# Two-block hybrid-attention network with gated FFNs and seven-product down projections

A Trainium2 kernel in Tile, and a series of changes to it. Each change is traced through the code, then its result is given.

The kernel queues its matrix multiplications as jobs, and `run` walks them as units: a plain job is one unit, and a pair job is seven units, one per entry of `PRODS`. Raw weights arrive by DMA into two `"raw"` slots. They are cut ahead of use into high and low parts in six `"w"` slots, so that TensorE can form nearly fp32 products from three passes. A pair job computes a two-by-two block product with seven multiplications: `left_sums` forms the weight sums, `seven` the activation sums, and `pair_steps` multiplies and adds the results into two tiles of `self.h`. PSUM is shared out among the tags `"mm"`, `"s"` and `"t"` with two slots each, and most SBUF tiles share the 64 slots of tag `"g"`. Tile derives the semaphores from the tile accesses, and `self.pin` keeps chosen instructions in program order.

## The inputs

The reference program's inputs, by name, type and shape:

~~~text
x: float32 [1, 512, 1024]
meta_tokens: float32 [16, 1024]
attn_norm: float32 [2, 1024]
w_in: float32 [2, 1024, 3096]
w_alpha_up: float32 [2, 16, 256]
b_alpha: float32 [2, 256]
b_forget: float32 [2, 8]
gla_norm: float32 [2, 512]
fox_norm: float32 [2, 512]
w_out: float32 [2, 1024, 1024]
ffn_norm: float32 [2, 1024]
w_up: float32 [2, 1024, 5632]
conv_w: float32 [2, 3, 5632]
conv_b: float32 [2, 5632]
w_down: float32 [2, 2816, 1024]
final_norm: float32 [1024]
meta_tokens_2: float32 [16, 1024]
norm_mix_g_2: float32 [1, 1024]
w_in_2: float32 [1, 1024, 8776]
w_attn_out_2: float32 [1, 1024, 1024]
conv_w_2: float32 [1, 3, 1024]
w_conv_out_2: float32 [1, 1024, 1024]
w_out_2: float32 [1, 1024, 1024]
norm_ffn_g_2: float32 [1, 1024]
w_gate_2: float32 [1, 1024, 2816]
w_up_2: float32 [1, 1024, 2816]
w_down_2: float32 [1, 2816, 1024]
norm_final_g_2: float32 [1024]
~~~

## The kernel

This version passes the check below. Parts that the changes do not touch are left out, as marked.

~~~python
from collections import deque
from contextlib import ExitStack
import concourse.bass as bass
import concourse.tile as tile
from concourse import mybir
from concourse._compat import with_exitstack
F32 = mybir.dt.float32
F32R = mybir.dt.float32r
BF16 = mybir.dt.bfloat16
AF = mybir.ActivationFunctionType
ALU = mybir.AluOpType
AX = mybir.AxisListType
META = 16
SEQ = 512
L = META + SEQ
D = 1024
KT = D // 128
NF = 22
EPS = 1e-6
NEG = -3.0e38
MARK = -3.4e38
SENT = 3.3e38
BLK = [(0, META)] + [(META + 128 * j, 128) for j in range(4)]
HALF = 272
FULL = [(0, 264), (264, 264)]
TAIL = [(12, 258), (270, 258)]
SEQT = [(META, SEQ)]
DEPTH = 2
IDX_SCALE = (8 ** -0.5) * (64 ** -0.5)
ATT_SCALE = 128 ** -0.5
THIRDS = [list(range(0, 8)), list(range(8, 16)), list(range(16, 22))]
WTILES = 6
PRODS = {1: ("a11", "b11"), 2: ("a12", "b21"), 6: ("s2", "t2"), 5: ("s1", "t1"), 4: ("a22", "t4"),
         7: ("s3", "t3"), 3: ("s4", "b22")}
class Net:
    def __init__(self, ctx, tc, a):
        self.tc, self.nc, self.a = tc, tc.nc, a
        pool = lambda name, bufs, **kw: ctx.enter_context(tc.tile_pool(name=name, bufs=bufs, **kw))
        self.const = pool("const", 1)
        self.slots = pool("slots", 64)
        self.opool = pool("opool", 3)
        self.rawp = pool("rawp", 2)
        self.wp = pool("wp", WTILES)
        self.small = pool("small", 12)
        self.mid = pool("mid", 3)
        self.meta = pool("meta", 1)
        self.psm = pool("psm", 2, space=bass.MemoryType.PSUM)
        self.pss = pool("pss", 2, space=bass.MemoryType.PSUM)
        self.pst = pool("pst", 2, space=bass.MemoryType.PSUM)
        self.uid = 0
        self.jobs = []
        self.queue = deque()
        self.pipe = []
        self.rate = 1.0
    def n(self, s):
        self.uid += 1
        return f"{s}{self.uid}"
    def pin(self, ins):
        return self.tc.keep_in_program_order(ins)
    def G(self, dt=F32):
        return self.slots.tile([128, L], dt, tag="g", name=self.n("g"))
    def S(self, w=16):
        return self.small.tile([128, 16], F32, tag="sm", name=self.n("sm"))
    def M(self):
        return self.mid.tile([128, 128], F32, tag="md", name=self.n("md"))
    def PS(self, kind="ps"):
        return self.pss.tile([128, 512], F32, tag="s", name=self.n(kind))
    def PT(self, kind="pt"):
        return self.pst.tile([128, 512], F32, tag="t", name=self.n(kind))
    def constants(self):
        nc, c = self.nc, self.const
        it = self.mid.tile([128, 128], mybir.dt.int32, tag="md", name="it")
# ... lines 73 to 75 left out
        self.ident = c.tile([128, 128], F32, name="ident")
        nc.vector.tensor_scalar(self.ident, df, 0.0, None, op0=ALU.is_equal)
        self.identb = c.tile([128, 128], BF16, name="identb")
        nc.vector.tensor_copy(self.identb, self.ident)
        self.fmask = c.tile([128, 128], F32, name="fmask")
        nc.vector.tensor_scalar(self.fmask, df, 0.0, NEG, op0=ALU.is_gt, op1=ALU.mult)
        self.maskb = c.tile([128, 128], BF16, name="maskb")
        nc.vector.tensor_scalar(self.maskb, df, 0.0, -1.0e30, op0=ALU.is_gt, op1=ALU.mult)
        self.ones = c.tile([128, 128], F32, name="ones")
        nc.vector.memset(self.ones, 1.0)
        self.mhalf = c.tile([128, 16], F32, name="mhalf")
        nc.vector.memset(self.mhalf, -0.5)
        self.sel = c.tile([72, 8, 128], BF16, name="sel")
# ... lines 89 to 93 left out
        self.c3 = c.tile([72, L], BF16, name="c3")
        nc.vector.memset(self.c3, 0.0)
        self.bf = c.tile([40, 2], F32, name="bf")
        self.km, self.gvm = c.tile([128, 512], F32, name="km"), c.tile([128, 512], F32, name="gvm")
        nc.gpsimd.memset(self.km, 0.0)
        nc.gpsimd.memset(self.gvm, 0.0)
        self.wa = c.tile([128, 2, 256], F32, name="wa")
        nc.gpsimd.memset(self.wa, 0.0)
        self.fvm, self.fvms, self.dvm = [], [], []
        for x in range(2):
            self.fvm.append(c.tile([128, 128], F32, name=f"fvm{x}"))
            self.fvms.append([c.tile([128, 128], F32R, name=f"fvms{x}{b}") for b in range(2)])
            self.dvm.append(c.tile([128, 128], F32, name=f"dvm{x}"))
            for t in (self.fvm[x], self.fvms[x][0], self.fvms[x][1], self.dvm[x]):
                nc.gpsimd.memset(t.bitcast(F32), 0.0)
    def vectors(self):
# ... lines 110 to 128 left out
        self.cv = self.const.tile([128, pos], F32, name="cv")
        cuts = [0, 16] + list(range(144, pos, 128)) + [pos]
        self.vrows = []
        for t0, t1 in zip(cuts, cuts[1:]):
            st = self.G()
            for k, v in flat.items():
                b = self.vbase[k]
                lo, hi = max(t0, b), min(t1, b + v.shape[0])
                if lo < hi:
                    yield nc.sync.dma_start(st[lo - t0:hi - t0, :128], v[lo - b:hi - b])
            self.vrows.append((t0, t1 - t0, st))
    def vectors_t(self, t0, sz, st):
        ps = self.PT("vectorsT_")
        self.nc.tensor.transpose(ps[:, :sz], st[:sz, :128], self.ident[:sz, :sz])
        self.nc.vector.tensor_copy(self.cv[:, t0:t0 + sz], ps[:, :sz])
    def vectors_rest(self):
        for r in self.vrows[1:]:
            self.vectors_t(*r)
        self.fg = self.const.tile([128, 8], F32, name="fg")
        self.nc.vector.tensor_tensor(self.fg, self.vec("fin", 0, 8), self.vec("mix2", 0, 8), op=ALU.mult)
    def vec(self, k, i, n=1):
        b = self.vbase[k] + i
        return self.cv[:, b:b + n]
    def copy(self, eng, out, in_):
        if eng == "a":
            self.nc.scalar.activation(out, in_, AF.Copy)
        else:
            self.nc.vector.tensor_copy(out, in_)
    def lo_sub(self, out, x, hi, eng=None):
        (eng or self.nc.vector).tensor_tensor(out, x, hi.bitcast(F32), op=ALU.subtract)
    def lo_scaled(self, out, x, g, hi):
        self.nc.vector.scalar_tensor_tensor(out, x, g, hi.bitcast(F32), op0=ALU.mult, op1=ALU.subtract)
    def rsqrt_small(self, out, x, scale, n, rows=128):
        v = self.S()
        self.nc.vector.tensor_scalar(v[:rows, :n], x, scale, EPS, op0=ALU.mult, op1=ALU.add)
        self.nc.gpsimd.tensor_tensor(out, v[:rows, :n], self.mhalf[:rows, :n], op=ALU.pow)
    def hs_of(self, src, gain, lo, t0=0, t1=L, hi=None):
        h = hi[0] if hi else self.G(F32R)
        l = hi[1] if hi else self.G(F32R)
        self.nc.scalar.activation(h[:, t0:t1], src, AF.Copy, scale=gain)
        self.lo_scaled(l[:, t0:t1], src, gain, h[:, t0:t1])
        return h, l
    def sq_acc(self, acc, src, first, scale=1.0, t0=0, t1=L):
        nc = self.nc
        if first:
            nc.scalar.activation(acc[:, t0:t1], src, AF.Square, scale=scale)
            return
        tmp = self.G()
        nc.scalar.activation(tmp[:, t0:t1], src, AF.Square, scale=scale)
        nc.gpsimd.tensor_tensor(acc[:, t0:t1], tmp[:, t0:t1], acc[:, t0:t1], op=ALU.add)
    def token_sums(self, acc):
        ps = self.PT("token_sumsT_")
        for j, (b, _) in enumerate(BLK):
            self.nc.tensor.matmul(ps[:, j:j + 1], lhsT=acc[:, b:b + 128], rhs=self.ones[:, 0:1],
                                  start=True, stop=True)
        return ps
# ... lines 185 to 196 left out
    def norm_r(self, acc):
        ps = self.token_sums(acc)
        r = self.S()
        self.rsqrt_small(r[:, :5], ps[:, :5], 1.0 / D, 5)
        return r
    def norm_at(self, first, sums, spread):
        self.jobs[first].setdefault("at", {}).setdefault(4, []).append(sums)
        self.jobs[first]["defer"] = 2
        self.jobs[first + 1].setdefault("at", {}).setdefault(1, []).append(spread)
    def chunk(self, segs, K, zero=0):
        return dict(segs=segs, K=K, zero=zero, raw=None)
    def job(self, ch, off, rhs, toks, evac, side=()):
        self.jobs.append(dict(ch=ch, off=off, rhs=rhs, toks=toks, evac=evac, side=list(side), w=None))
    def load(self, ch):
        if ch["raw"] is not None:
            return
        raw = self.rawp.tile([128, 8, 256], F32, tag="raw", name=self.n("raw"))
        if ch["zero"]:
            self.nc.vector.memset(raw[:, :, :ch["zero"]], 0.0)
        for src, off in ch["segs"]:
            w = src.shape[-1]
            self.nc.sync.dma_start(raw[:, :ch["K"], off:off + w], src)
        ch["raw"] = raw
    def wtile(self):
        return self.wp.tile([128, 1024], F32R, tag="w", name=self.n("w"))
    def pair_job(self, ch, rhs, t0, n, out):
        self.jobs.append(dict(ch=ch, rhs=rhs, t0=t0, n=n, out=out, side=[], w={}, pair=True))
    def left_sums(self, jb):
        nc, ch = self.nc, jb["ch"]
        self.load(ch)
        n = ch["K"] // 2
        v = ch["raw"][:, :2 * n].rearrange("p (k z) c -> p z k c", z=2)
        a11, a12, a21, a22 = [v[:, z, :, 128 * x:128 * x + 128] for x in range(2) for z in range(2)]
        s1, s2, s4 = [self.G()[:, :128 * n].rearrange("p (k c) -> p k c", k=n) for _ in range(3)]
        nc.vector.tensor_tensor(s1, a21, a22, op=ALU.add)
        self.pin(nc.gpsimd.tensor_tensor(a21, a21, a11, op=ALU.add))
        self.pin(nc.gpsimd.tensor_tensor(s2, a21, a22, op=ALU.add))
        self.pin(nc.gpsimd.tensor_tensor(s4, s2, a12, op=ALU.add))
        jb["left"] = dict(a11=a11, a12=a12, a22=a22, s1=s1, s2=s2, s3=a21, s4=s4)
    def split_product(self, jb, q):
        nc, ch = self.nc, jb["ch"]
        self.load(ch)
        n = ch["K"] // 2
        src = jb["left"][PRODS[q][0]]
        w = self.wtile()
        hi, lo = [w[:, o:o + 128 * n].rearrange("p (k c) -> p k c", k=n) for o in (0, 512)]
        nc.scalar.activation(hi, src, AF.Copy)
        nc.vector.tensor_tensor(lo, src, hi.bitcast(F32), op=ALU.subtract)
        jb["w"][q] = (hi, lo)
    def seven(self, f1, f2, t0, n, eng):
        nc = self.nc
        A, B = slice(t0, t0 + n), slice(t0 + n, t0 + 2 * n)
        t12, t34 = self.G(), self.G()
        eng.tensor_tensor(t12[:, :n], f1[:, B], f1[:, A], op=ALU.subtract)
        eng.tensor_tensor(t12[:, n:2 * n], f2[:, B], t12[:, :n], op=ALU.subtract)
        eng.tensor_tensor(t34[:, n:2 * n], f2[:, A], t12[:, n:2 * n], op=ALU.subtract)
        eng.tensor_tensor(t34[:, :n], f1[:, B], f2[:, B], op=ALU.subtract)
        b1 = self.G(F32R)
        nc.scalar.activation(b1[:, :n], f1[:, A], AF.Copy)
        self.lo_sub(b1[:, n:2 * n], f1[:, A], b1[:, :n])
        X = dict(b11=(b1[:, :n], b1[:, n:2 * n]))
        for names, src in ((("t1", "t2"), t12[:, :2 * n]), (("t3", "t4"), t34[:, :2 * n]),
                           (("b21", "b22"), f2[:, t0:t0 + 2 * n])):
            hi, lo = self.G(F32R), self.G(F32R)
            nc.scalar.activation(hi[:, :2 * n], src, AF.Copy)
            self.lo_sub(lo[:, :2 * n], src, hi[:, :2 * n])
            for x, nm in enumerate(names):
                X[nm] = (hi[:, n * x:n * x + n], lo[:, n * x:n * x + n])
        return X
    def pair_steps(self, jb, prods):
        nc, t0, n = self.nc, jb["t0"], jb["n"]
        rhs = jb["rhs"]()
        A, B = slice(t0, t0 + n), slice(t0 + n, t0 + 2 * n)
        h1, h2 = jb["out"]()
        z = jb.setdefault("z", {})
        for q in prods:
            if q in (1, 4, 6):
                z[q] = self.PS("mmS_")[:, :n]
            elif q in (2, 5):
                t = self.psm.tile([128, 2, 512], F32, tag="mm", name=self.n("mm"))
                z[q], z[{2: 3, 5: 7}[q]] = t[:, 0, :n], t[:, 1, :n]
                if q == 2:
                    z["c"] = t[:, :, :n]
        for k in range(len(rhs)):
            for q in prods:
                hi, lo = jb["w"][q]
                xh, xl = rhs[k][PRODS[q][1]]
                for pi, (w, x) in enumerate(((hi, xh), (hi, xl), (lo, xh))):
                    nc.tensor.matmul(z[q], lhsT=w[:, k, :], rhs=x, start=k == 0 and pi == 0,
# ... lines 286 to 290 left out
                yield
        pin = self.pin
        with self.tc.high_priority(offset=400):
            for q in prods:
                jb["w"].pop(q)
                if q == 1:
                    z["u"], z["v"] = self.G(), self.G()
                    pin(nc.scalar.activation(z["u"][:, :n], z[1], AF.Copy))
                    pin(nc.gpsimd.tensor_tensor(h1[:, A], h1[:, A], z["u"][:, :n], op=ALU.add))
                elif q == 6:
                    pin(nc.vector.tensor_tensor(z["v"][:, :n], z[6], z["u"][:, :n], op=ALU.subtract))
                elif q == 5:
                    pin(nc.vector.tensor_tensor(z["v"][:, n:2 * n], z[5], z["v"][:, :n], op=ALU.add))
                    pin(nc.gpsimd.tensor_tensor(h2[:, t0:t0 + 2 * n], h2[:, t0:t0 + 2 * n], z["v"][:, :2 * n], op=ALU.add))
                    pin(nc.gpsimd.tensor_tensor(h1[:, B], h1[:, B], z["v"][:, n:2 * n], op=ALU.subtract))
                elif q == 7:
                    hv = h2[:, t0:t0 + 2 * n].rearrange("p (a b) -> p a b", a=2)
                    pin(nc.vector.tensor_tensor(hv, z[7].unsqueeze(1).to_broadcast([128, 2, n]), hv, op=ALU.add))
                elif q == 3:
                    hv = h1[:, t0:t0 + 2 * n].rearrange("p (a b) -> p a b", a=2)
                    pin(nc.vector.tensor_tensor(hv, z["c"], hv, op=ALU.add))
                elif q == 4:
                    pin(nc.vector.tensor_tensor(h2[:, A], z[4], h2[:, A], op=ALU.add))
    def split(self, jb, pin=False):
        nc, ch = self.nc, jb["ch"]
        self.load(ch)
        K = ch["K"]
        keep = self.pin if pin else lambda x: x
        if jb.get("packed"):
            w = self.wtile().rearrange("p (k c) -> p k c", k=8)
            keep(nc.scalar.activation(w[:, :K, :64], ch["raw"][:, :K, :64], AF.Copy))
            keep(nc.vector.tensor_tensor(w[:, :K, 64:], ch["raw"][:, :K, :64], w[:, :K, :64].bitcast(F32), op=ALU.subtract))
            jb["w"] = (w, None)
            return
        src = ch["raw"][:, :K, jb["off"]:jb["off"] + 128]
        hi, lo = [self.wtile().rearrange("p (k c) -> p k c", k=8) for _ in range(2)]
        keep(nc.scalar.activation(hi[:, :K], src, AF.Copy))
        keep(nc.vector.tensor_tensor(lo[:, :K], src, hi[:, :K].bitcast(F32), op=ALU.subtract))
        jb["w"] = (hi, lo)
    def push(self, *fns):
        self.queue.extend(fns)
    def push_unit(self, stages):
        self.pipe.insert(0, list(stages))
        for u in self.pipe:
            if u:
                f = u.pop(0)
                if f:
                    self.queue.append(f)
        while self.pipe and not self.pipe[-1]:
            self.pipe.pop()
    def drain_pipe(self):
        while self.pipe:
            for u in self.pipe:
                if u:
                    self.queue.append(u.pop(0) or (lambda: None))
            while self.pipe and not self.pipe[-1]:
                self.pipe.pop()
    def pump(self, n):
        while n > 0 and self.queue:
            self.queue.popleft()()
            n -= 1
    def steps(self, jb):
        nc = self.nc
        ps = self.psm.tile([128, 2, 512], F32, tag="mm", name=self.n("mm"))
        hi, lo = jb["w"]
        rhs = jb["rhs"]()
        order = jb.get("order") or list(range(len(rhs)))
        for ki, k in enumerate(order):
            for f in jb.get("at", {}).get(ki, ()):
                f()
            if self.late and ki == self.late[0]:
# ... lines 362 to 364 left out
            xh, xl = rhs[k]
            passes = [(hi, xh), (hi, xl)] + ([(lo, xh)] if lo is not None else [])
            for pi, (w, x) in enumerate(passes):
                for b, (t, n) in enumerate(jb["toks"]):
# ... lines 369 to 381 left out
                jb["evac"](ps)
    def units(self, jb):
        if not jb.get("pair"):
            return [(jb, None, 1 if jb.get("packed") else 2)]
        return [(jb, [q], 1) for q in PRODS]
    def run(self):
        self.credit, self.late = 0.0, None
        units = [u for jb in self.jobs for u in self.units(jb)]
        chunks = []
        for jb, _, _ in units:
            if not any(c is jb["ch"] for c in chunks):
                chunks.append(jb["ch"])
        left = {id(c): sum(u[0]["ch"] is c for u in units) for c in chunks}
        cut = [2]
        def loads():
            used = sum(left[id(c)] == 0 for c in chunks)
            for c in chunks[:used + 2]:
                self.load(c)
        def cut_to(u):
            jb, g, _ = units[u]
            if g is None:
                self.split(jb)
            else:
                for q in g:
                    self.split_product(jb, q)
            left[id(jb["ch"])] -= 1
            loads()
        sums = {}
        for x, (jb, g, _) in enumerate(units):
            if g and 1 in g:
                sums.setdefault(x - 6 if units[x - 1][1] else x - 2, []).append(jb)
        for u in range(2):
            left[id(units[u][0]["ch"])] -= 1
        u = 0
        while u < len(units):
            g = units[u:u + 2] if u == 0 else units[u:u + 1]
            for jb in sums.get(u, ()):
                self.left_sums(jb)
            if u:
                while cut[0] < len(units) and sum(x[2] for x in units[u:cut[0] + 1]) <= WTILES:
                    cut_to(cut[0])
                    cut[0] += 1
            else:
                loads()
            gens = []
            for jb, prods, _ in g:
                if prods is None or 1 in prods:
                    for s in jb["side"]:
                        s()
                    if jb.get("flush"):
                        self.drain_pipe()
                        self.pump(10 ** 6)
                    self.rate = jb.get("rate", self.rate)
                gens.append(self.steps(jb) if prods is None else self.pair_steps(jb, prods))
            while gens:
                gens = [x for x in gens if next(x, self) is not self]
            u += len(g)
        self.drain_pipe()
        self.pump(10 ** 6)
    @staticmethod
    def v(t, toks):
        t0 = toks[0][0]
        n = sum(c for _, c in toks)
        return t[:, t0:t0 + n].rearrange("p (a b) -> p a b", a=len(toks))
    @staticmethod
    def psv(ps, toks):
        return ps[:, :len(toks), :toks[0][1]]
    def scaled(self, ps, toks, rs, out=None, extra=None):
        out = out if out is not None else self.G()
        if extra is None:
            self.nc.vector.tensor_tensor(self.v(out, toks), self.psv(ps, toks), self.v(rs, toks), op=ALU.mult)
        else:
            self.nc.vector.scalar_tensor_tensor(
                self.v(out, toks), self.psv(ps, toks), extra, self.v(rs, toks), op0=ALU.mult, op1=ALU.mult)
        return out
    def log_sigmoid_parts(self, ps, bias, mz, t):
        nc = self.nc
        nc.scalar.activation(t, ps, AF.Abs, bias=bias)
        nc.vector.tensor_scalar(mz, ps, bias, 0.0, op0=ALU.add, op1=ALU.min)
    def gates(self, i, sm, st):
        nc = self.nc
        R = slice(32, 40)
# ... lines 464 to 466 left out
        def pre(m):
            bias = self.vec("ba", 2 * i + m)
            for a, n in ((0, HALF), (HALF, L - HALF)):
                ps = self.PS("gla_gateS_")
                nc.tensor.matmul(ps[:, :n], lhsT=self.wa[:, i, 128 * m:128 * m + 128], rhs=sm[:, a:a + n],
                                 start=True, stop=True)
                self.log_sigmoid_parts(ps[:, :n], bias, mzs[1 + m][:, a:a + n], ts[1 + m][:, a:a + n])
        def exps():
            for t, r in zip(ts, rows):
                nc.scalar.activation(t[r, :], t[r, :], AF.Exp, scale=-1.0)
        def logs():
            for t, r in zip(ts, rows):
                self.pin(nc.scalar.activation(t[r, :], t[r, :], AF.Ln, bias=1.0))
        def fox():
            c, z["r"] = self.G(), self.G()
            nc.vector.tensor_tensor_scan(c[R, :], mzs[0][R, :], ts[0][R, :], 0.0, op0=ALU.add, op1=ALU.subtract)
            nc.scalar.activation(self.c3[R, :], c[R, :], AF.Copy)
            nc.gpsimd.tensor_tensor(z["r"][R, :], c[R, :], self.c3[R, :], op=ALU.subtract)
        def fox_rest():
            r = z["r"]
            c2 = self.slots.tile([128, L], BF16, tag="g", name=self.n("g"))
            self.pin(nc.scalar.activation(c2[R, :], r[R, :], AF.Copy))
            self.pin(nc.scalar.activation(self.c3[0:8, :], r[R, :], AF.Copy))
            nc.gpsimd.tensor_tensor(self.c3[64:72, :], r[R, :], c2[R, :], op=ALU.subtract)
        def scan(m):
            lb, e, t, mz = self.G(), self.G(), ts[1 + m], mzs[1 + m]
            for a, n in [(0, META)] + [(META + 64 * c, 64) for c in range(8)]:
                nc.vector.tensor_tensor_scan(lb[:, a:a + n], mz[:, a:a + n], t[:, a:a + n], 0.0,
                                             op0=ALU.add, op1=ALU.subtract)
            lv = lb[:, META:].rearrange("p (c t) -> p c t", t=64)
            nc.gpsimd.tensor_tensor(e[:, META:].rearrange("p (c t) -> p c t", t=64), lv,
                                    lv[:, :, 63:64].to_broadcast([128, 8, 64]), op=ALU.subtract)
            nc.vector.tensor_scalar(e[:, :META], lb[:, :META], lb[:, META - 1:META], None, op0=ALU.subtract)
            lbs.append(lv)
            es.append(e)
        def decays():
            for m in range(2):
                nc.scalar.activation(es[m], es[m], AF.Exp, scale=-1.0 / 16)
                st["e"].append(es[m])
                for b in range(2):
                    dec = self.small.tile([128, 16], F32, tag=f"dec{2 * m + b}", bufs=2, name=self.n("dec"))
# ... lines 508 to 513 left out
        return [lambda: pre(0), lambda: pre(1), exps, logs, fox, lambda: scan(0), lambda: scan(1), fox_rest, decays]
    def to_tokens(self, src, dst, dmeta, mcol, eng):
        nc = self.nc
        pt = self.PT("to_tokensT_")
        for j in range(4):
            b, _ = BLK[j + 1]
            nc.tensor.transpose(pt[:, 128 * j:128 * j + 128], src[:, b:b + 128], self.ident)
        self.copy(eng, dst[:, :512], pt)
        pm = self.PT("to_tokensT_")
        nc.tensor.transpose(pm[:META, :128], src[:, :META], self.ident)
        self.copy("v", dmeta[:META, mcol:mcol + 128], pm[:META, :128])
    def attend_p(self, P, j, vt, vm):
# ... lines 526 to 538 left out
    def fox_k(self, st, t):
        nc = self.nc
        st["kl"], st["kh"] = [], []
        for b in range(2):
            R, O = slice(64 * b, 64 * b + 64), slice(64 - 64 * b, 128 - 64 * b)
# ... lines 544 to 550 left out
    def stack_q(self, t, b, t0=0):
        R, O = slice(64 * b, 64 * b + 64), slice(64 - 64 * b, 128 - 64 * b)
        q = self.G(F32R)
        self.nc.scalar.activation(q[R, t0:], t[R, t0:], AF.Copy)
        self.lo_sub(q[O, t0:], t[R, t0:], q[R, t0:])
        return q
    def stacked_scores(self, ps, q, kh, kl, q0, a, n, stop):
        self.nc.tensor.matmul(ps[:, :n], lhsT=q[:, q0:q0 + 128], rhs=kh[:, a:a + n], start=True, stop=False)
        self.nc.tensor.matmul(ps[:, :n], lhsT=q[:, q0:q0 + 128], rhs=kl[:, a:a + n], start=False, stop=stop)
    def fox_prep(self, st, p):
# ... lines 561 to 567 left out
        for b in range(2):
            C = slice(64 * b, 64 * b + 64)
# ... lines 570 to 576 left out
        for b in range(2):
            C = slice(64 * b, 64 * b + 64)
            nc.scalar.activation(st["vms"][b][:META, :64], pm[:META, C], AF.Copy)
            self.lo_sub(st["vms"][b][:META, 64:], pm[:META, C], st["vms"][b][:META, :64])
        st["O"] = self.opool.tile([128, 5, 128], F32, tag="o", name=self.n("o"))
        nc.gpsimd.memset(st["O"][:, 0, :], 0.0)
        st["oT"] = self.G()
        st["sums"] = self.small.tile([128, 16], F32, tag="fsum", bufs=2, name=self.n("fsum"))
    def fox_gates(self, st, p):
        nc = self.nc
        st["cb"] = []
        for b in range(2):
            cb = self.G()
            for a, n in ((0, HALF), (HALF, L - HALF)):
                ps = self.PS("foxC_")
                self.pin(
                    nc.tensor.matmul(ps[:, :n], lhsT=self.sel[:, 2 * p + b, :], rhs=self.c3[:, a:a + n],
                                     start=True, stop=True))
                nc.scalar.activation(cb[:, a:a + n], ps[:, :n], AF.Copy)
            st["cb"].append(cb)
    def fox_unit(self, st, b, j, group):
# ... lines 598 to 600 left out
        N = q0 + qs
        parts = [(0, N)] if N <= 512 else [(0, HALF), (HALF, N - HALF)]
        u = {}
        def scores():
            P, mx = self.G(), self.S()
            col = st["sums"][:qs, 2 * j + b:2 * j + b + 1]
            for x, (a, n) in enumerate(parts):
                ps = self.PS("foxS_")
                last = a + n == N
                self.stacked_scores(ps, st["q"][b], st["kh"][b], st["kl"][b], q0, a, max(n, 256), not last)
                if last:
                    nc.tensor.matmul(ps[:, n - qs:n], lhsT=self.identb, rhs=self.maskb[:, :qs], start=False, stop=True)
# ... lines 613 to 618 left out
        def trans_meta():
            pm = self.PT("foxT_")
            nc.tensor.transpose(pm[:, :128], u["P"][:, :128], self.ident)
            PM = self.M()
            nc.vector.tensor_copy(PM, pm[:, :128])
            rc = self.S()
            nc.vector.reciprocal(rc[:META, 0:1], st["sums"][:META, b:b + 1])
            o = self.PT("foxV_")
            nc.tensor.matmul(o[:, :64], lhsT=PM, rhs=st["vm"][:, r:r + 64], start=True, stop=True)
            nc.vector.tensor_scalar(st["O"][:META, 0, r:r + 64], o[:META, :64], rc[:META, 0:1], None, op0=ALU.mult)
        def trans():
            odd = j % 2
            if odd:
                for z in "hl":
                    group[z] = [self.G(F32R)[:, :512].rearrange("p (k c) -> p k c", k=2) for _ in range((j + 1) // 2)]
                    nc.gpsimd.tensor_tensor(group[z][j // 2][:, 1, 0:128], self.ident, self.ident, op=ALU.subtract)
                group["m"] = self.G(F32R)[:, :512].rearrange("p (z c) -> p z c", z=2)
            C = slice(0, 128) if odd else slice(128, 256)
# ... lines 637 to 665 left out
    def fox_pair(self, st, i, p, mix, last):
# ... lines 667 to 669 left out
        for hf in range(2):
            for b in range(2):
                group = {}
                for j in (2 * hf + 1, 2 * hf + 2):
                    stages = self.fox_unit(st, b, j, group)
                    if hf == 1 and b == 1 and j == 4:
                        stages += [lambda: self.fox_norm(st)]
                        if not last:
                            stages += [None, lambda: self.fox_scale(st), lambda: self.fox_tail(st, i, p, mix)]
                    self.push_unit(stages)
        if last:
            self.drain_pipe()
    def fox_norm(self, st):
        nc = self.nc
        O = st["O"]
        rc = self.S()
        nc.vector.reciprocal(rc[:, :8], st["sums"][:, 2:10])
        pt = self.PT("foxN_")
        for j in range(4):
# ... lines 689 to 692 left out
        sq = self.opool.tile([128, 5, 128], F32, tag="o", name=self.n("o"))
# ... lines 694 to 698 left out
    def fox_scale(self, st):
        O, rs = st["O"], st["rs"]
        self.pin(
            self.nc.vector.tensor_tensor(O.rearrange("p j (h d) -> p (j h) d", h=2),
                                         O.rearrange("p j (h d) -> p (j h) d", h=2),
                                         rs[:, :10].unsqueeze(2).to_broadcast([128, 10, 64]), op=ALU.mult))
    def fox_tail(self, st, i, p, mix):
        nc = self.nc
        O = st["O"]
        hi, lo = self.G(F32R), self.G(F32R)
        g = self.vec("fox", 4 * i + p)
        for t0, t1, js in ((0, HALF, (0, 1, 2)), (HALF, L, (3, 4))):
            pt = self.PT("foxN_")
            for j in js:
                b = BLK[j][0] - t0
                self.pin(nc.tensor.transpose(pt[:, b:b + 128], O[:, j, :], self.ident))
            nc.scalar.activation(hi[:, t0:t1], pt[:, :t1 - t0], AF.Copy, scale=g)
            self.lo_scaled(lo[:, t0:t1], pt[:, :t1 - t0], g, hi[:, t0:t1])
        mix[4 + p] = (hi, lo)
    def gla_k(self, st, m, gk):
# ... lines 719 to 725 left out
        for b in range(2):
# ... lines 727 to 729 left out
            for e in range(2):
                R = slice(64 * e, 64 * e + 64)
# ... lines 732 to 737 left out
    def gla_v(self, st, h, gv):
        vt = self.G()
        self.to_tokens(gv, vt, self.gvm, 128 * h, "a")
        st["gvt"].append(vt)
    def gla_states(self, st, m):
        nc = self.nc
        def first():
            S0 = self.meta.tile([128, 256], F32, tag=f"s0{m}", name=self.n("s0"))
            ps = self.PS("gla_statesS_")
            for b in range(2):
                C = slice(128 * (2 * m + b), 128 * (2 * m + b) + 128)
# ... lines 749 to 752 left out
        def head(b):
            def f():
                h = 2 * m + b
                S, ps = self.G(), self.PS("gla_statesS_")
                for j in range(4):
                    C = slice(128 * j, 128 * j + 128)
                    nc.tensor.matmul(ps[:, C], lhsT=st["kt"][h][:, C], rhs=st["gvt"][h][:, C], start=True, stop=True)
                cur = st["S0"][m][64:, 128 * b:128 * b + 128]
                for c in range(8):
                    e, C = c % 2, slice(128 * (c // 2), 128 * (c // 2) + 128)
                    R, Q = slice(64 * e, 64 * e + 64), slice(64 - 64 * e, 128 - 64 * e)
# ... lines 764 to 769 left out
    def head_norm(self, ps, rows, n, out):
# ... lines 771 to 775 left out
        self.rsqrt_small(rs[:rows, :n], ss[:rows, :n], 1.0 / 128, n, rows)
        if out is not ps:
            nc.scalar.activation(out[:rows, :128 * n], ps[:rows, :128 * n], AF.Copy)
        ov = out[:rows, :128 * n].rearrange("p (h d) -> p h d", d=128)
        def scale():
            self.pin(
                nc.vector.tensor_tensor(ov, ov, rs[:rows, :n].unsqueeze(2).to_broadcast([rows, n, 128]), op=ALU.mult))
        return scale
    def gla_q(self, st, m, t):
        nc = self.nc
        for b in range(2):
            B = slice(64 * b, 64 * b + 64)
# ... lines 788 to 795 left out
    def gla_out(self, st, m):
        nc = self.nc
        z = {}
        def head(b, half):
            def f():
                h = 2 * m + b
                gq, S = st["gq"][h], st["S"][h]
                if half == 0:
                    if b == 0:
                        z["om"] = self.meta.tile([128, 256], F32, tag=f"om{m}", name=self.n("om"))
# ... lines 806 to 811 left out
                for j in (2 * half, 2 * half + 1):
                    C = slice(128 * j, 128 * j + 128)
# ... lines 814 to 826 left out
    def gla_tail(self, st, i, h, gr, mix):
        nc = self.nc
        g = self.vec("gla", 4 * i + h)
        hi, lo, y = self.G(F32R), self.G(F32R), self.G()
        for t0, t1 in ((0, HALF), (HALF, L)):
            pt = self.PT("gla_tailT_")
            hf = 0 if t0 == 0 else 1
            if hf == 0:
                self.pin(nc.tensor.transpose(pt[:, :128], st["om"][h], self.ident))
            for x in range(2):
                o = (META if hf == 0 else 0) + 128 * x
# ... lines 838 to 843 left out
    def wcols(self, w, c0, n, k0=0, k1=None):
        k1 = w.shape[0] if k1 is None else k1
        return w[k0:k1, c0:c0 + n].rearrange("(k p) c -> p k c", p=128)
    def layer(self, i):
# ... lines 848 to 853 left out
        def cols(c0, n=128):
            return self.wcols(w_in, c0, n)
        nr = {}
        def sums():
            nr["r"] = self.first_r() if i == 0 else self.norm_r(self.acc)
        def spread():
            self.rs = self.spread(nr["r"])
        def ev_sm(ps):
            t, sm = self.G(), self.G()
            R = slice(0, 64)
            nc.scalar.activation(self.v(t, FULL)[R], self.psv(ps, FULL)[64:], AF.Copy)
            nc.vector.tensor_tensor(self.v(t, FULL)[R], self.psv(ps, FULL)[R], self.v(t, FULL)[R], op=ALU.add)
            nc.vector.tensor_tensor(sm[R, :], t[R, :], self.rs[R, :], op=ALU.mult)
            nc.gpsimd.memset(sm[64:, :], 0.0)
            self.push(*self.gates(i, sm, st))
# ... lines 869 to 872 left out
        def ev_fk(p):
            return lambda ps: self.fox_k(fst[p], self.scaled(ps, FULL, self.rs))
        def ev_fq(p):
            def f(ps):
                t = self.scaled(ps, FULL, self.rs, extra=0.125)
                fst[p]["q"] = [self.stack_q(t, b) for b in range(2)]
            return f
        def ev_fv(p):
            def f(ps):
                fst[p]["fv"] = self.scaled(ps, FULL, self.rs)
                self.fox_pair(fst[p], i, p, mix, p == 3)
            return f
        def ev_gk(m):
            def f(ps):
                t = self.scaled(ps, FULL, self.rs)
                self.push(lambda: self.gla_k(st, m, t))
            return f
        def ev_gv(h):
            def f(ps):
                t = self.scaled(ps, FULL, self.rs)
                self.push(lambda: self.gla_v(st, h, t))
                if h == 3:
                    self.gla_states(st, 0)
                    self.gla_states(st, 1)
            return f
        def ev_gq(m):
            def f(ps):
                self.gla_q(st, m, self.scaled(ps, FULL, self.rs, extra=0.125))
                self.push(*self.gla_out(st, m))
                if m == 0:
                    self.push(lambda: self.fox_scale(fst[3]))
                else:
                    self.push(*st["scale"][0], lambda: self.fox_tail(fst[3], i, 3, mix))
            return f
# ... lines 907 to 949 left out
        TO = FULL if i == 0 else TAIL
# ... lines 951 to 959 left out
        T = FULL if i == 0 else TAIL
# ... lines 961 to 964 left out
        def ffn_start():
            self.hs = nxt["hs"]
        def ffn_sums():
            nr["f"] = self.norm_r(nxt["acc"])
        def ffn_spread():
            self.rs = self.spread(nr["f"])
        def conv(ps, t):
            U = self.scaled(ps, T, self.rs)
            A = self.G()
# ... lines 974 to 979 left out
        def ev_u(t):
            def f(ps):
                tmpu[t] = conv(ps, t)
            return f
        def ev_g(t):
            def f(ps):
                A = conv(ps, NF + t)
# ... lines 987 to 1013 left out
        TD = FULL if i == 0 else SEQT
# ... lines 1015 to 1072 left out
    def index_scores(self, qi, box, j):
        nc = self.nc
        q0, qs = BLK[j + 1]
        N = q0 + qs
        parts = [(0, N)] if N <= 512 else [(0, HALF), (HALF, N - HALF)]
        z = {}
        def head(h):
            if h == 0:
                z["sc"] = box["sc"][j] = self.slots.tile([128, L + 4], F32, tag="g", name=self.n("g"))
            sc, w = z["sc"], box["w"]
            R = self.G()
# ... lines 1084 to 1095 left out
        def round_(r):
            sc, mx = z["sc"], self.S()
            self.pin(nc.vector.max(mx[:, :8], sc[:, :N + 4]))
            self.pin(nc.vector.match_replace(sc[:, :N + 4], mx[:, :8], sc[:, :N + 4], MARK))
            if r == 16:
                nc.vector.tensor_scalar(sc[:, :N], sc[:, :N], MARK, -1.0e30, op0=ALU.not_equal, op1=ALU.mult)
                nc.vector.tensor_tensor(sc[:, N - 128:N], sc[:, N - 128:N], self.fmask, op=ALU.min)
        return [lambda h=h: head(h) for h in range(8)], [lambda r=r: round_(r) for r in range(17)]
    def dsa_unit(self, d, j, box):
        nc = self.nc
        q0, qs = BLK[j + 1]
        N = q0 + qs
# ... lines 1108 to 1123 left out
        def trans():
            u["blocks"] = self.attend_p(u["P"], j + 1, d["vt"], d["vm"])
# ... lines 1126 to 1134 left out
    def block2(self, nxt):
# ... lines 1136 to 1145 left out
        def cols(c0, n=128):
            return self.wcols(w_in, c0, n)
        def start():
            self.hs = nxt["hs2"]
        nr = {}
        def sums():
            p1 = self.token_sums(nxt["accf"])
            r1, t, r2, rt = self.S(), self.S(), self.S(), self.S()
# ... lines 1154 to 1176 left out
            def ev(ps, x=x):
                t = self.scaled(ps, SEQT, self.rs)
                for b in range(2):
                    qi[2 * x + b] = self.stack_q(t, b, META)
            self.job(ch, 128 * (x % 2), hs, SEQT, ev, side=[start] if x == 0 else [])
        def ev_kw(ps):
# ... lines 1183 to 1192 left out
            w = self.meta.tile([128, 32], F32, tag="wi", name="wi")
# ... lines 1194 to 1206 left out
        def ev_cu(k):
            def f(ps):
                U = self.G()
                nc.scalar.activation(self.v(U, TAIL), self.psv(ps, TAIL), AF.Copy)
                nc.gpsimd.tensor_tensor(U[:, 12:], U[:, 12:], box["rs2"][:, 12:], op=ALU.mult)
                tmp[("u", k)] = U
            return f
        def ev_cc(k):
            def f(ps):
                U = tmp.pop(("u", k))
                X = self.scaled(ps, TAIL, U)
                A = self.G()
# ... lines 1219 to 1225 left out
        def ev_cb(k):
            def f(ps):
                A = tmp.pop(("c", k))
                Y = self.scaled(ps, SEQT, A)
                hi, lo = self.G(F32R), self.G(F32R)
                nc.scalar.activation(hi[:, META:], Y[:, META:], AF.Copy)
                self.lo_sub(lo[:, META:], Y[:, META:], hi[:, META:])
                ycv[k] = (hi, lo)
            return f
# ... lines 1235 to 1248 left out
        def ev_gate(k):
            def f(ps):
                t = self.scaled(ps, SEQT, self.rs)
                nc.scalar.activation(t[:, META:], t[:, META:], AF.Sigmoid)
                gate[k] = t
            return f
        def ev_co(k):
            def f(ps):
                t = gate.pop(k)
                nc.vector.tensor_tensor(self.v(t, SEQT), self.psv(ps, SEQT), self.v(t, SEQT), op=ALU.mult)
                yb[k] = t
            return f
# ... lines 1261 to 1273 left out
                def prep():
                    d["vt"] = self.G()
                    d["vm"] = self.dvm[h % 2]
                    self.to_tokens(d["v"], d["vt"], d["vm"], 0, "a")
                    d["y"] = ya[h] = (self.G(F32R), self.G(F32R))
# ... lines 1279 to 1284 left out
        def ev_hd(h, key, toks):
            def f(ps):
                hd[h][key] = self.scaled(ps, toks, self.rs)
            return f
# ... lines 1289 to 1340 left out
        def ffn_start():
            self.hs = fin["hs"]
        def ffn_sums():
            nr["f"] = self.norm_r(fin["acc"])
        def ffn_spread():
            self.rs = self.spread(nr["f"])
        def ev_g(t):
            def f(ps):
                z = self.scaled(ps, SEQT, self.rs)
                nc.scalar.activation(z[:, META:], z[:, META:], AF.Silu)
                nc.gpsimd.tensor_tensor(z[:, META:], z[:, META:], self.rs[:, META:], op=ALU.mult)
                tmp[("g", t)] = z
            return f
# ... lines 1354 to 1381 left out
        def downs(x):
            ts = THIRDS[x]
            for k in range(0, KT, 2):
                ch = self.chunk([(self.wcols(w_d, 128 * k, 256, 128 * ts[0], 128 * (ts[-1] + 1)), 0)], len(ts))
                self.pair_job(ch, lambda: [act[t // 2] for t in ts[::2]], META, SEQ // 2,
                              lambda k=k: self.h[k:k + 2])
        def downs_last(t0, n, ev):
            ts = THIRDS[2]
            for k in range(KT):
                if k % 2 == 0:
                    ch = self.chunk([(self.wcols(w_d, 128 * k, 256, 128 * ts[0], 128 * (ts[-1] + 1)), 0)], len(ts))
                self.job(ch, 128 * (k % 2), lambda: [act[t] for t in ts], [(t0, n)], ev(k))
        def ev_last(hf):
            z = {}
            T = slice(META + 256 * hf, META + 256 * hf + 256)
# ... lines 1397 to 1441 left out
    def finish_sums(self, z, hf):
        nc = self.nc
        ps = self.PT("finishT_")
        for j in range(2):
            b, _ = BLK[2 * hf + j + 1]
            nc.tensor.matmul(ps[:, j:j + 1], lhsT=z["acc"][:, b:b + 128], rhs=self.ones[:, 0:1], start=True, stop=True)
        z["r"] = self.S()
        self.rsqrt_small(z["r"][:, :2], ps[:, :2], 1.0 / D, 2)
    def finish_rows(self, z, hf):
        nc = self.nc
        for j in range(2):
            r0 = 128 * (2 * hf + j)
            for x in range(2):
# ... lines 1455 to 1459 left out
                nc.sync.dma_start(self.out[0, r0:r0 + 128, 512 * x:512 * x + 512], y[:, :512])
    def load_meta(self, src, eng):
        tiles = [self.G(), self.G()]
        for x, t in enumerate(tiles):
            eng.dma_start(t[:META, :512], src[:, 512 * x:512 * x + 512])
        return tiles
    def begin(self):
# ... lines 1467 to 1482 left out
        self.sums = self.small.tile([128, 16], F32, tag="xsum", bufs=1, name="xsum")
# ... lines 1484 to 1505 left out
    def first_r(self):
        t, r = self.S(), self.S()
        self.nc.vector.tensor_tensor(t[:, :5], self.sums[:, :5], self.sums[:, 8:13], op=ALU.add)
        self.rsqrt_small(r[:, :5], t[:, :5], 1.0 / D, 5)
        return r
# ... lines 1511 to 1524 left out
    def begin_hs(self, k):
        self.hs.append(self.hs_of(self.h[k], self.vec("attn", k), None))
# ... lines 1527 to 1534 left out
    def second():
        net.hs, net.acc = nxt["hs2"], nxt["acc2"]
# ... lines 1537 to 1553 left out
_INS = ['x', 'meta_tokens', 'attn_norm', 'w_in', 'w_alpha_up', 'b_alpha', 'b_forget', 'gla_norm', 'fox_norm',
# ... lines 1555 to 1557 left out
_OUTS = [((1, 512, 1024), 'float32')]
def kernel(**inputs):
# ... lines 1560 to 1566 left out
    for name in _INS:
        arr = _np.ascontiguousarray(inputs[name])
        arrays[f"in_{name}_dram"] = arr
        args.append(nc.dram_tensor(f"in_{name}_dram", arr.shape, _mybir.dt.from_np(arr.dtype), kind="ExternalInput").ap())
    for i, (shape, dtype) in enumerate(_OUTS):
        dt = _mybir.dt.from_np(_np.dtype(dtype))
        args.append(nc.dram_tensor(f"out_{i}_dram", shape, dt, kind="ExternalOutput").ap())
# ... lines 1574 to 1579 left out
~~~

## The check

Each version is built for the chip and then run in the instruction-level simulator with its race detector on. The run must end, and the outputs must be finite and agree with the reference within bounds. A version can fail by a data race (a PSUM bank conflict among them), a semaphore race, a deadlock, NaN or inf, wrong values, a read of memory that it has not written, or a refusal by the build. The simulator fills memory that was never written with NaN and refuses most reads of bytes that still belong to an earlier tile. Tile gives a tile its slot at its first write; tiles of one tag take their slots in the order in which the code first writes them, while other ready work may be reordered; a deadlock over slots is found when the kernel is built.

## Change 1, to the kernel above

~~~diff
--- before.py
+++ after.py
@@ -30,8 +30,8 @@
 ATT_SCALE = 128 ** -0.5
 THIRDS = [list(range(0, 8)), list(range(8, 16)), list(range(16, 22))]
 WTILES = 6
-PRODS = {1: ("a11", "b11"), 2: ("a12", "b21"), 6: ("s2", "t2"), 5: ("s1", "t1"), 4: ("a22", "t4"),
-         7: ("s3", "t3"), 3: ("s4", "b22")}
+PRODS = {1: ("a11", "b11"), 6: ("s2", "t2"), 5: ("s1", "t1"), 7: ("s3", "t3"), 4: ("a22", "t4"),
+         2: ("a12", "b21"), 3: ("s4", "b22")}
 class Net:
     def __init__(self, ctx, tc, a):
         self.tc, self.nc, self.a = tc, tc.nc, a
~~~

The change reorders the `PRODS` table, so that the seven products of each pair job are cut, multiplied and evacuated as 1, 6, 5, 7, 4, 2, 3. Two things are to be checked: whether `z["u"]`, `z["v"]` and both halves of `z["c"]` are complete before each evacuation that reads them, and whether the `"mm"` and `"s"` PSUM slots come free in the new order of first writes.

`z["u"]` is written from `z[1]` in the `q == 1` branch and read in the `q == 6` branch; 1 is still first and 6 is second. That branch fills columns `:n` of `z["v"]`. The `q == 5` branch, third, reads them, fills `n:2 * n`, and only then reads `:2 * n`. `z["c"]` covers `z[2]` and `z[3]`, products six and seven, and is read only under `q == 3`. Each half of their tile is 512 fp32 wide, one bank. The Trainium skill's page "PSUM — Partial Sum Buffer" says a starting matmul clears written-bits only in its own bank, so product 3 leaves the sum of product 2 alone.

First writes per job run `"s"` for 1, `"s"` for 6, `"mm"` for 5 and 7, `"s"` for 4, `"mm"` for 2 and 3. The first `"mm"` tile is last read under `q == 7`, before product 2 opens the second, so in the order of the code a job has one of its two `"mm"` tiles open at a time, and two slots suffice. Each `"s"` tile is read only by its own branch, which needs no later product. `left_sums` still precedes the cutting, so `s2` exists when product 6 is cut second. Every wait points backwards.

Verdict: it passes the check.

Result: the version passed the check.

## Change 2, to the kernel above

~~~diff
--- before.py
+++ after.py
@@ -237,6 +237,8 @@
         nc, ch = self.nc, jb["ch"]
         self.load(ch)
         n = ch["K"] // 2
+        if "left" not in jb:
+            self.left_sums(jb)
         src = jb["left"][PRODS[q][0]]
         w = self.wtile()
         hi, lo = [w[:, o:o + 128 * n].rearrange("p (k c) -> p k c", k=n) for o in (0, 512)]
@@ -415,14 +417,14 @@
         u = 0
         while u < len(units):
             g = units[u:u + 2] if u == 0 else units[u:u + 1]
-            for jb in sums.get(u, ()):
-                self.left_sums(jb)
             if u:
                 while cut[0] < len(units) and sum(x[2] for x in units[u:cut[0] + 1]) <= WTILES:
                     cut_to(cut[0])
                     cut[0] += 1
             else:
                 loads()
+            for jb in sums.get(u, ()):
+                self.left_sums(jb)
             gens = []
             for jb, prods, _ in g:
                 if prods is None or 1 in prods:
~~~

The change moves the `left_sums` loop in `run` behind the cutting loop and lets `split_product` call `left_sums` when `jb` has no `"left"`. Two things are to be checked: whether `left_sums`, which adds `a11` into `a21` in place, runs exactly once per pair job, and whether the raw chunk is loaded and its `"raw"` slot still held wherever `left_sums` now reads it.

Let x be the unit of product 1 of a pair job that follows a plain job. `sums` files that job under `x - 2`. At u = x - 2 the cutting loop adds weights 2 + 2 + 1 = 5 and then 6, both within `WTILES`, so units x and x + 1 are cut there. `split_product` finds no `"left"` and calls `left_sums`, which leaves a21 + a11 in `a21`. The moved loop then runs at the same u and calls `left_sums` again, with no test. `a21` becomes a21 + 2·a11, and `jb["left"]` is replaced by sums built from the altered block. A pair job that follows another is filed under `x - 6`, before its first cut at x - 5, and gets one call.

The raw chunk is in place: five of its seven units are uncut, so `loads` reaches only this chunk and the next, which fit the two `"raw"` slots.

Products 1, 2 and 4 read `a11`, `a12` and `a22`, which are intact. Products 6, 5, 7 and 3 are cut afterwards from the second set, which is the set for a block a21 + a11. `h2` therefore gains an extra a11 times `f1`, and the values are wrong.

Verdict: it gives wrong values.

Result: the version gave wrong values.

~~~text
output 0 (1, 512, 1024): relative error 3.444e-01 (under 2e-2 is asked for); farthest at (0, 377, 244): -20.587446212768555 for 7.76501989364624
~~~

## Change 3, to the kernel above

~~~diff
--- before.py
+++ after.py
@@ -423,6 +423,8 @@
                     cut[0] += 1
             else:
                 loads()
+            for jb in sums.get(u, ()):
+                self.left_sums(jb)
             gens = []
             for jb, prods, _ in g:
                 if prods is None or 1 in prods:
~~~

The change adds to `run`, after the cutting and loading step, another loop that calls `left_sums` for the jobs in `sums.get(u, ())`. Two things are to be checked: whether `a21` in the raw chunk still holds the loaded block whenever `left_sums` reads it as such, and whether the `"g"` slots suffice for every `s1`, `s2` and `s4` that `left_sums` allocates.

The earlier loop over `sums.get(u, ())` stays ahead of the cutting, and the new loop walks the same list at the same u. `left_sums` carries no guard, so every pair job gets two calls. The first reads `a21` as loaded, forms `s1` from it and stores a21 + a11 back into the raw chunk. `load` returns early in the second call, since `ch["raw"]` is set, so the block is not fetched again. The second call forms `s1` as a21 + a11 + a22, stores a21 + 2·a11, builds `s2` and `s4` on that, and replaces `jb["left"]`.

The first `s1`, `s2` and `s4` are touched only by the adds of the first call: between the calls at most products 1 and 2 of the job are cut, and these read `a11` and `a12`. Their `"g"` slots come free once those adds are done, waiting on nothing from the second set, so the slots close no circle.

Products 6, 5, 7 and 3 are thus cut as if the block were a21 + a11. In every pair job `h2` receives an additional a11 times `f1`, and the output leaves the bound.

Verdict: it gives wrong values.

Result: the version gave wrong values.

~~~text
output 0 (1, 512, 1024): relative error 6.347e-01 (under 2e-2 is asked for); farthest at (0, 11, 168): 24.222454071044922 for -3.367640495300293
~~~
